# A change to a kernel

A Trainium2 kernel in raw Bass. Each change is traced through the code before it is run; then its result is given, and at the end why.

## The inputs

From the reference program:

~~~python
D_MODEL = 1024
BATCH = 1
SEQ = 1024
DEPTH = 2
DEC_BATCH = 8
DEC_SEQ = 1
PAST_LEN = 2048
PAGE_SIZE = 128
HEAD_DIM = 64
MIX_WIDTH = D_MODEL
N_HEADS = MIX_WIDTH // HEAD_DIM
H_A = N_HEADS // 2
H_B = N_HEADS - H_A
W_A = H_A * HEAD_DIM
W_B = H_B * HEAD_DIM
DILATED_PATTERNS = ((128, 1), (512, 4), (2048, 16))
WIN_MAX = max(w for w, _ in DILATED_PATTERNS)
BAND_BLOCK = 128
ROPE_THETA = 500000.0
ROT_DIM = HEAD_DIM // 4
MLSTM_CHUNK = 128
D_FF = 11 * D_MODEL // 4
CONV_W = 3
PLE_DIM = 256
RMS_EPS = 1e-6
NEG_INF = -1e30
IN_SPLITS = (W_A, 2 * W_A, 3 * W_A, 3 * W_A + W_B, 3 * W_A + 2 * W_B, 3 * W_A + 3 * W_B, 3 * W_A + 4 * W_B)
IN_COLS = 3 * W_A + 4 * W_B + 2 * H_B
kernel_name = 'dilated_mlstm_hybrid_step'
_drawn_inputs = setup_inputs
def setup_inputs(seed: int = 0) -> dict:
    key = jax.random.key(seed)
    ks = jax.random.split(key, 28)
    f32 = jnp.float32
    nrm = lambda k, shape, scale: jax.random.normal(k, shape, f32) * scale
    gain = lambda k, shape: 1.0 + 0.05 * jax.random.normal(k, shape, f32)
    w_buf = min(WIN_MAX, PAST_LEN)
    b_gates = jnp.concatenate([nrm(ks[10], (DEPTH, H_B), 0.1),
                               3.0 + 2.0 * jax.random.uniform(ks[11], (DEPTH, H_B), f32)], axis=-1)
    return {
        'x_prompt': nrm(ks[0], (BATCH, SEQ, D_MODEL), 1.0),
        'x_sample': nrm(ks[1], (DEC_BATCH, DEC_SEQ, D_MODEL), 1.0),
        'cache_win_k': nrm(ks[2], (DEPTH, DEC_BATCH, w_buf, H_A, HEAD_DIM), 1.0),
        'cache_win_v': nrm(ks[3], (DEPTH, DEC_BATCH, w_buf, H_A, HEAD_DIM), 1.0),
        'state_C': nrm(ks[4], (DEPTH, DEC_BATCH, H_B, HEAD_DIM, HEAD_DIM), 0.1),
        'state_n': nrm(ks[5], (DEPTH, DEC_BATCH, H_B, HEAD_DIM), 0.5),
        'state_m': nrm(ks[6], (DEPTH, DEC_BATCH, H_B), 0.5),
        'state_conv': nrm(ks[7], (DEPTH, DEC_BATCH, CONV_W - 1, D_FF), 1.0),
        'p_prompt': nrm(ks[8], (DEPTH, BATCH, SEQ, PLE_DIM), 1.0),
        'p_sample': nrm(ks[9], (DEPTH, DEC_BATCH, DEC_SEQ, PLE_DIM), 1.0),
        'norm_mix': gain(ks[12], (DEPTH, D_MODEL)),
        'w_in': nrm(ks[13], (DEPTH, D_MODEL, IN_COLS), D_MODEL ** -0.5),
        'q_norm': gain(ks[14], (DEPTH, HEAD_DIM)),
        'k_norm': gain(ks[15], (DEPTH, HEAD_DIM)),
        'b_gates': b_gates,
        'out_norm_a': gain(ks[16], (DEPTH, W_A)),
        'out_norm_b': gain(ks[17], (DEPTH, W_B)),
        'w_out': nrm(ks[18], (DEPTH, MIX_WIDTH, D_MODEL), MIX_WIDTH ** -0.5),
        'norm_ffn': gain(ks[19], (DEPTH, D_MODEL)),
        'w_up': nrm(ks[20], (DEPTH, D_MODEL, 2 * D_FF), D_MODEL ** -0.5),
        'conv_w': nrm(ks[21], (DEPTH, CONV_W, D_FF), CONV_W ** -0.5),
        'conv_b': nrm(ks[22], (DEPTH, D_FF), 0.02),
        'w_down': nrm(ks[23], (DEPTH, D_FF, D_MODEL), D_FF ** -0.5),
        'norm_ple': gain(ks[24], (DEPTH, D_MODEL)),
        'w_ple_gate': nrm(ks[25], (DEPTH, D_MODEL, D_MODEL), D_MODEL ** -0.5),
        'w_ple_proj': nrm(ks[26], (DEPTH, PLE_DIM, D_MODEL), PLE_DIM ** -0.5),
    }
def setup_inputs(seed=0):
    import zlib
    import numpy as np
    out = dict(_drawn_inputs(seed))
    spreads = {}
    factors = {'conv_b': 3.434, 'norm_ple': 4.709}
    for name, (base, spread) in spreads.items():
        noise = np.random.default_rng([zlib.crc32(name.encode()), seed]).standard_normal(out[name].shape)
        drawn = base * np.exp(spread * noise) if base else spread * noise
        out[name] = __import__('jax').numpy.asarray(drawn.astype(out[name].dtype))
    for name, factor in factors.items():
        out[name] = (out[name] * factor).astype(out[name].dtype)
    return out
~~~

## The kernel

This version passes the check below. Parts that the changes do not touch are left out, as marked.

~~~python
from contextlib import ExitStack
import math
import numpy as np
import concourse.bass as bass
from concourse import mybir
F32 = mybir.dt.float32
F32R = mybir.dt.float32r
I32 = mybir.dt.int32
ALU = mybir.AluOpType
ACT = mybir.ActivationFunctionType
AX = mybir.AxisListType
P = 128
# ... lines 13 to 16 left out
NB = 8
TOK = SEQ + NB
NT = SEQ // P
CH = TOK // 3
PAST = 2048
HD = 64
NH = 8
WA = NH * HD
PAIRS = NH // 2
# ... lines 26 to 29 left out
CW = 3
PLE = 256
EPS = 1e-6
SCALE = HD ** -0.5
# ... lines 34 to 41 left out
NVEC = 2 * NB + CW + 1
# ... lines 43 to 137 left out
ROUND = {3: (0, 0), 4: (0, 1), 5: (1, 0), 7: (1, 1)}
# ... lines 139 to 145 stand in the diff
    w_hi=NBLK, w_split=NBLK * PIECES, gemm_done=GEMM_ALL, vec_in=32, x_spilled=64, x_back0=16, x_back1=16, ygain_in=16, gout_in=32,
    split_hi=72, split_lo=72, sq_ready=72, sq_used=72, ss_ready=7, rstd_done=6, root_first=6, rcol_done=1,
    tile_first=6, tile_summed=6, gz_abs=1, gz_ln=1, lf_done=1, gates_read=9, z_done=72, qk_norm=12, qk_ssq=12, qk_rs=12, turned=40, q_evac=20, k_evac=20,
    s_ready=32, s_masked=64, p_done=64, t0_ready=64, t1_ready=32, pt0=64, pt1=32, o_ready=32, oc_done=32, ob_ready=32, o_read=32,
# ... lines 150 to 156 stand in the diff
    gate_read=66, conv_1=66, gelu_done=66, y_val=66, y_hi=66, y_lo=66, dn_read=264, p_in=32, pt_ready=9,
# ... lines 158 to 163 left out
def since(l):
    def at(sem, v):
        return sem, l * PER[sem.name] - FIRST.get(sem.name, 0) + v
    return at
class Steps:
    def __init__(self, eng, step):
        self.eng, self.step, self.n = eng, step, {}
    def __call__(self, ins, sem=None, wait=True):
        sem = self.step if sem is None else sem
        key = sem.name
        self.n[key] = self.n.get(key, 0) + 1
# ... lines 175 to 177 left out
def build(nc, A, O):
    with ExitStack() as ctx:
# ... lines 180 to 183 left out
        def shared(name, shape, before, stack=ctx):
# ... lines 185 to 188 left out
        lo, lof = shared("lo", [P, KT, TOK], "vectors")
# ... lines 190 to 192 left out
        ident = sb("ident", [P, P])
# ... lines 194 to 214 left out
        kvb = sb("kvb", [P, 4, WA], F32, mid)
# ... lines 216 to 240 left out
        mh = sb("mh", [P, 2, HD // 2], F32, mid)
# ... lines 242 to 256 left out
        ps = ctx.enter_context(nc.psum_tensor("ps", [P, 8, 512], F32))
# ... lines 258 to 260 left out
        Zd = nc.dram_tensor("z_scratch", [7, NB, WA], F32).ap()
# ... lines 262 to 279 left out
        z_done, qk_norm, qk_ssq, qk_rs, turned, q_evac, k_evac = [sem(n) for n in (
            "z_done", "qk_norm", "qk_ssq", "qk_rs", "turned", "q_evac", "k_evac")]
# ... lines 282 to 293 left out
        a_ready, sc_done, ws_done, n_ready, n_read, u_ready, c_upd, ct_ready, ct_done, c_stored = [sem(n) for n in (
            "a_ready", "sc_done", "ws_done", "n_ready", "n_read", "u_ready", "c_upd", "ct_ready", "ct_done", "c_stored")]
        zb_in, mz_in, mo_in = sem("zb_in"), sem("mz_in"), sem("mo_in")
        kq_used, st_ready, sp_max, sp_exp, pj_ready, pj_back, pj_done = [sem(n) for n in (
            "kq_used", "st_ready", "sp_max", "sp_exp", "pj_ready", "pj_back", "pj_done")]
# ... lines 299 to 313 left out
        ctx.enter_context(nc.allow_non_contiguous_dma(reason="small vectors"))
# ... lines 315 to 354 left out
            return early[32 * l + r:32 * l + r + n, 0:DFF]
# ... lines 356 to 366 stand in the diff
            if s >= 16:
                return lof[:, 4096 + (s - 16) * WA:4096 + (s - 15) * WA].rearrange("p (k n) -> p k n", k=4)
            return hif.rearrange("p (k n) -> p k n", k=KT)[:, 4 * (s % 2):4 * (s % 2) + 4, tok(s // 2)]
        def y_stage(t):
            if t < 2:
                return kvb[:, 2 * t:2 * t + 2, :].rearrange("p a c -> p (a c)")
# ... lines 373 to 377 left out
        def one_hot(h, n, g=0):
            return ident[32 * g:32 * g + NH, 32 * g + h:32 * g + h + 1].to_broadcast([NH, n])
# ... lines 380 to 382 left out
        def _(sp):
# ... lines 384 to 392 left out
            sp.dma_start(ident[:, :], A["c_ident"]).then_inc(ident_in, 16)
# ... lines 394 to 426 left out
            for l in range(DEPTH):
# ... lines 428 to 440 left out
                def store_pair(p):
                    z, h2, first = p % 2, p % PAIRS, 0 if p < PAIRS else 3
                    cols = slice(h2 * P, h2 * P + P)
                    if p < PAIRS:
                        sp.wait_ge(*at(qk_norm, 3 * (p + 1)))
                    sp.wait_ge(*at(z_done, (NT + 1) * (p + 1)))
                    for c in range(2):
                        sp.dma_start(Zd[first + c, :, cols], zt[0:NB, z, NT, c * P:(c + 1) * P]).then_inc(z_stored[z], 16)
                    vv = zt[0:NB, z, NT, VO:OG].rearrange("p (e d) -> p e d", e=2)[:, :, 0:HD]
                    sp.dma_start(Zd[first + 2, :, cols].rearrange("b (e d) -> b e d", e=2), vv).then_inc(z_stored[z], 16)
                    if p < PAIRS:
# ... lines 452 to 454 left out
                        for e in range(2):
                            a = VO + e * (HD + 1)
                            sp.dma_start(vo[:, :, 2 * h2 + e, :], zt[:, z, 0:NT, a:a + HD]).then_inc(z_stored[z], 16)
# ... lines 458 to 460 left out
                        sp.dma_start(vs[:, 2 * h2:2 * h2 + 2, :], vv).then_inc(z_stored[z], 16)
                def store_memory(q):
                    sp.wait_ge(*at(ct_done, q + 1))
                    cp = O["C_p"][l].rearrange("z h v k -> v (z h) k")
                    sp.dma_start(cp[:, 2 * q:2 * q + 2, :], cT[:, :].rearrange("v (h k) -> v h k", h=2)).then_inc(c_stored, 16)
                    npv = O["n_p"][l].rearrange("z h k -> (z h k)").rearrange("(q a) -> q a", a=1)
                    for e in range(2):
                        a = e * (HD + 1) + HD
                        sp.dma_start(npv[q * P + e * HD:q * P + (e + 1) * HD, :], Cst2[e * HD:(e + 1) * HD, q % 2, a:a + 1]).then_inc(c_stored, 16)
                def load_keys(i):
                    b, r = divmod(i, 3)
                    if i >= 2:
                        sp.wait_ge(*at(kq_used, i - 1))
                    if r == 0:
                        sp.dma_start(kvb[:, 2 + b % 2, :], Zd[0, b:b + 1, :].to_broadcast([P, WA])).then_inc(q_in[b % 2], 16)
                    sp.dma_start(kvb[:, i % 2, :], cached("cache_win_k", b, r)).then_inc(k_in[i % 2], 16)
# ... lines 477 to 483 left out
                def load_strips(t):
                    sp.wait_ge(*at(gemm_done, GEMM_IN + (NT + 1) * (2 * PAIRS - 1) + t + 1))
                    load_values(2 * t)
                    load_values(2 * t + 1)
# ... lines 488 to 509 left out
                for p in range(PAIRS, 2 * PAIRS - 1):
                    h2 = p % PAIRS
                    if p == PAIRS:
                        for z in range(2):
                            sp.wait_ge(*at(z_stored[z], stored_value(PAIRS - 2 + z)))
                        load_keys(0)
                        load_keys(1)
                        sp.wait_ge(*at(rows_done, 1))
                        for g in range(1, 4):
                            sp.dma_start(rowr[32 * g:32 * g + NH, :], rowr[0:NH, :]).then_inc(r_in, 16)
                        sp.dma_start(Gd[0], gz[0:NB, NT, 0:NH]).then_inc(mg_stored, 16)
# ... lines 521 to 531 stand in the diff
                            for j in range(2):
                                sp.dma_start(mg[x:P:2, j:j + 1], Gd[j].rearrange("b h -> (b h)").rearrange("(q a) -> q a", a=1)).then_inc(mz_in, 16)
                            sp.dma_start(mg[x:P:2, 2:3], A["state_m"][l].rearrange("b h -> (b h)").rearrange("(q a) -> q a", a=1)).then_inc(mz_in, 16)
                            sp.dma_start(mn[x:P:2, :], A["state_n"][l].rearrange("b h k -> (b h) k")).then_inc(mz_in, 16)
# ... lines 536 to 538 left out
                    sp.wait_ge(*at(o_exp, h2 + 1))
                    sp.dma_start(Zd[6, :, h2 * P:h2 * P + P], zt[0:NB, p % 2, NT, OG:ZW]).then_inc(z_stored[p % 2], 16)
                    sp.wait_ge(*at(yb_done, NT * (h2 + 1)))
                    yv = Yd[0:SEQ, p * P:p * P + P].rearrange("(t p) c -> p t c", p=P)
                    sp.dma_start(yv, yb[:, :, :]).then_inc(yb_stored[1], 16)
                    store_memory(h2)
                last = 2 * PAIRS - 1
# ... lines 546 to 553 stand in the diff
                sp.dma_start(mz[:, 2 * HD:2 * HD + 32], Zd[5].rearrange("b (r d) -> (b r) d", d=32)).then_inc(mz_in, 16)
                sp.dma_start(lof[:, 0:2048], A["state_C"][l].rearrange("b h (x v) k -> (b h x) (v k)", x=2)).then_inc(cst_in, 16)
# ... lines 556 to 558 left out
                sp.wait_ge(*at(rb_ready, 2 * PAIRS))
# ... lines 560 to 565 stand in the diff
                sp.dma_start(Zd[6, :, WA - P:WA], zt[0:NB, last % 2, NT, OG:ZW]).then_inc(z_stored[last % 2], 16)
                sp.wait_ge(*at(z_stored[1], stored_value(last)))
                sp.dma_start(mz[:, 2 * HD + 32:3 * HD], Zd[6].rearrange("b (r d) -> (b r) d", d=32)).then_inc(mo_in, 16)
# ... lines 569 to 573 left out
                sp.dma_start(O["C_s"][l].rearrange("b h (x v) k -> (b h x) (v k)", x=2), lof[:, 0:2048]).then_inc(cs_out, 16)
# ... lines 575 to 579 left out
                sp.dma_start(Hd.rearrange("b (r d) -> (b r) d", d=32), mh[:, 0, :]).then_inc(mh_stored, 16)
                sp.dma_start(Sd[1].rearrange("b (r d) -> (b r) d", d=32), mh[:, 1, :]).then_inc(mh_stored, 16)
# ... lines 582 to 638 left out
            sp.wait_ge(c_stored, DEPTH * PER["c_stored"])
# ... lines 640 to 688 left out
        def _(pe):
# ... lines 690 to 733 left out
            for t in range(5):
                turn_x(t)
                if t == 1:
                    n = DEPTH * 3 * KT
                    pe.wait_ge(gst_in, 16 * 3 * DEPTH)
                    nc.tensor.transpose(ps[:, 6, 0:n], gst_rows(0, n), ident[0:n, 0:n]).then_inc(vectors_turned, 1)
            pe.wait_ge(const_set, 7)
            pe.wait_ge(vectors_set, 1)
            for l in range(DEPTH):
                at = since(l)
                B = l * NBLK
                def products(p, first, last):
                    width = in_width(p)
                    for n in range(first, last):
                        t, k = divmod(n, KT)
                        i = p * (NT + 1) + t
                        if k == 0 and p:
                            if 1 <= p <= PAIRS and t == 1:
                                pe.wait_ge(*at(pt1, far(NU * (p - 1))))
                            else:
                                pe.wait_ge(*at(z_done, z_before(p, t)))
                        elif k == 0 and t >= 5:
                            pe.wait_ge(*at(z_done, t - 4 if t == 5 else t - 3))
# ... lines 757 to 786 left out
                def turn_qk(p):
                    pe.wait_ge(*at(z_done, (NT + 1) * p + NT))
# ... lines 789 to 835 left out
                def turn_back(p, qb):
                    pe.wait_ge(*at(oc_done, NT * p + qb + 1))
                    nc.tensor.transpose(ps[:, 6, P:2 * P], oa[:, :], ident[:, :]).then_inc(ob_ready, 1)
                pe.wait_ge(*at(tl_done, 0))
                for t in range(NT):
# ... lines 841 to 844 left out
                    elif l == 0 and t == 3:
                        turn_vectors()
                    elif t == 1:
# ... lines 848 to 850 left out
                pe.wait_ge(*at(z_done, 6))
# ... lines 852 to 856 left out
                pe.wait_ge(*at(z_done, NT))
                scores(0, 0)
                pe.wait_ge(*at(k_evac, 1))
                for p in range(PAIRS):
                    for u in range(NU):
# ... lines 862 to 864 left out
                        elif e and p + 1 < PAIRS:
# ... lines 866 to 897 left out
                def gate_rows():
                    for j in range(4):
                        for x in range(4):
                            t = 4 * (j % 2) + x
                            mm = nc.tensor.transpose(ps[0:NH, j, x * P:(x + 1) * P],
                                                     gz[:, t, (j // 2) * NH:(j // 2 + 1) * NH], ident[:, :])
                    mm.then_inc(gr_ready, 1)
                def gate_columns():
                    pe.wait_ge(*at(rows_done, 1))
                    for c in range(NT):
                        nc.tensor.transpose(ps[:, 4, c * NH:(c + 1) * NH], att[0:NH, c * P:(c + 1) * P],
                                            ident[0:NH, 0:NH])
                        mm = nc.tensor.transpose(ps[:, 4, 64 + c * NH:64 + (c + 1) * NH],
                                                 att[0:NH, 3 * SEQ + c * P:3 * SEQ + (c + 1) * P], ident[0:NH, 0:NH])
# ... lines 912 to 916 left out
                def turn_y(t):
# ... lines 918 to 925 left out
                    for k in range(KT):
                        mm = nc.tensor.transpose(ps[:, y_bank(t) + k // 4, (k % 4) * m:(k % 4 + 1) * m],
                                                 y_stage(t)[0:m, k * P:(k + 1) * P], ident[0:m, 0:m])
                    mm.then_inc(yt_ready, 1)
                for q in range(PAIRS):
# ... lines 931 to 935 left out
                    def kq(c):
# ... lines 937 to 941 left out
                                                  qT[r, c * P:(c + 1) * P], start=True, stop=True)
# ... lines 943 to 955 stand in the diff
                            nc.tensor.matmul(ps[0:HD, 6, :].rearrange("p (k n) -> p k n", k=4), pZ[:, a:a + HD], value_place(i), start=(i == 0), stop=(i == 23)).then_inc(v_used, 1)
# ... lines 957 to 963 left out
                    else:
# ... lines 965 to 975 stand in the diff
                    pe.wait_ge(*at(n_read, NT * q))
# ... lines 977 to 981 left out
                    next_products(done[1], done[2])
                    pe.wait_ge(*at(q_evac, turned_value(p, 1)))
                    pe.wait_ge(*at(k_evac, turned_value(p, 1)))
                    pe.wait_ge(*at(ct_done, q))
                    for j in range(2):
                        for e in range(2):
                            mm = nc.tensor.matmul(ps[:, ((0, 1), (2, 5))[e][j], :], one_hot(2 * q + e, P, 2 * e + j),
                                                  row_part(2 * e + j, j), start=True, stop=True)
# ... lines 990 to 994 left out
                    for c in range(NT):
# ... lines 996 to 1003 left out
                        mm.then_inc(u_ready, 1)
# ... lines 1005 to 1011 stand in the diff
                        for e in range(2):
# ... lines 1013 to 1020 left out
                                         Cst, start=False, stop=True).then_inc(n_ready, 1)
# ... lines 1022 to 1027 stand in the diff
                        turn_y(1)
                    pe.wait_ge(*at(c_upd, 9 * (q + 1)))
                    for e in range(2):
                        mm = nc.tensor.transpose(ps[0:HD, turned_bank(q), e * P:(e + 1) * P], Cst[:, e * (HD + 1):e * (HD + 1) + HD], ident[:, :])
                    mm.then_inc(ct_ready, 1)
                pe.wait_ge(*at(n_read, NT * PAIRS))
                def turn_embedding(t):
# ... lines 1035 to 1041 left out
                    for k in range(2):
                        mm = nc.tensor.transpose(ps[:, t % 2, k * m:(k + 1) * m], src[:, k * P:(k + 1) * P], ident[0:m, 0:m])
# ... lines 1044 to 1046 left out
                for c in range(3):
# ... lines 1048 to 1050 left out
                    for o in range(KT):
# ... lines 1052 to 1056 left out
                        elif j >= 3:
# ... lines 1058 to 1171 left out
        def _(act):
            do = Steps(act, act_step)
            def scale_block(g, first, last):
# ... lines 1175 to 1177 left out
                for k in range(first, last):
                    w = raw[:, s, k * 256:(k + 1) * 256]
                    do(nc.scalar.activation(w, w, ACT.Identity, scale=gout[:, k:k + 1]), wait=(k + 1 == last))
# ... lines 1181 to 1204 left out
            def high(l, i, c, k):
                n = (3 * l + i) * KT + k
                do(nc.scalar.activation(hi[:, k, col(c)], X[:, k, col(c)], ACT.Identity, scale=gains[:, n:n + 1]), split_hi, wait=False)
# ... lines 1208 to 1226 left out
            for l in range(DEPTH):
                at = since(l)
                B = l * NBLK
                def z_evac(p, t):
# ... lines 1231 to 1244 left out
                    do(nc.scalar.activation(zt[0:m, z, t, 0:2 * P], src[:, 0:2 * P], ACT.Identity, scale=r), wait=False)
                    if p >= PAIRS:
                        do(nc.scalar.activation(zt[0:m, z, t, OG:ZW], src[:, 3 * P:4 * P], ACT.Identity, scale=r), wait=False)
# ... lines 1248 to 1257 left out
                def thin_scale(p):
                    z, r = p % 2, rcol[0:NB, NT:NT + 1]
                    act.wait_ge(*at(tile_summed, THIN.index(p) + 1))
                    if p >= PAIRS:
                        og = zt[0:NB, z, NT, OG:ZW]
                        do(nc.scalar.activation(og, og, ACT.Identity, scale=r), wait=False)
                    qk = zt[0:NB, z, NT, 0:2 * P]
                    do(nc.scalar.activation(qk, qk, ACT.Identity, scale=r), wait=False)
# ... lines 1266 to 1279 left out
                def probabilities(p, u):
# ... lines 1281 to 1284 left out
                    do(nc.scalar.activation(s, s, ACT.Exp, scale=SCALE, bias=nm[:, g % 2:g % 2 + 1],
                                             accum_out=dsum[:, g // 2 % 3, g % 2:g % 2 + 1]), p_done, wait=False)
# ... lines 1287 to 1297 left out
                def head_root(p, x):
# ... lines 1299 to 1301 left out
                    do(nc.scalar.activation(qs36[:, 1, hc], qs36[:, 1, hc], ACT.Exp, scale=-0.5), qk_rs, wait=False)
# ... lines 1303 to 1311 left out
                for t in range(NT + 1):
# ... lines 1313 to 1317 left out
                    elif t == NT - 1:
# ... lines 1319 to 1321 left out
                for p in range(PAIRS):
                    for u in range(NU):
# ... lines 1324 to 1335 left out
                        elif p + 1 < PAIRS:
# ... lines 1337 to 1345 left out
                        if p == 0 and u == 9:
                            act.wait_ge(*at(gz_abs, 1))
                            do(nc.scalar.activation(gt[:, :, :], gt[:, :, :], ACT.Exp, scale=-1.0))
                            do(nc.scalar.activation(gt[:, :, :], gt[:, :, :], ACT.Ln, bias=one1[:, :]), gz_ln)
                def output_gates(p):
                    act.wait_ge(*at(z_done, (NT + 1) * (p + 1)))
                    own = [zt[:, p % 2, 0:NT, OG:ZW], zt[0:NB, p % 2, NT, OG:ZW]]
                    for og in own:
                        do(nc.scalar.activation(og, og, ACT.Exp, scale=-1.0), wait=(og is own[1]))
                    for og in own:
                        do(nc.scalar.activation(og, og, ACT.Ln, bias=one1[0:og.shape[0], :]), wait=(og is own[1]))
                    for og in own:
                        do(nc.scalar.activation(og, og, ACT.Exp, scale=-1.0), o_exp if og is own[1] else None, wait=False)
                def output_squares(q, c):
                    act.wait_ge(*at(n_read, NT * q + c + 1))
                    do(nc.scalar.activation(oa[:, :], yb[:, c, :], ACT.Square, accum_out=ysq[:, q, c:c + 1]), ysq_done)
                def y_root_first(n, first, end):
                    own = slice(NT + 1 + first, NT + 1 + end)
                    act.wait_ge(*at(yr_sum, n))
                    do(nc.scalar.activation(yrs[:, own], ssq[:, own], ACT.Ln, scale=1.0 / WA, bias=eps[:, :]))
                    do(nc.scalar.activation(yrs[:, own], yrs[:, own], ACT.Exp, scale=-0.5), yr_first)
                def y_first(t):
# ... lines 1368 to 1370 left out
                    do(nc.scalar.activation(y, y, ACT.Identity, scale=yrs[:, t:t + 1]), ya_done, wait=False)
                for q in range(PAIRS):
# ... lines 1373 to 1381 left out
                    if q == 0:
# ... lines 1383 to 1385 left out
                        do(nc.scalar.activation(em[:, :, :], ps[:, 4, 64:128].rearrange("p (c h) -> p c h", c=NT), ACT.Exp, scale=-1.0), em_done)
# ... lines 1387 to 1393 left out
                    for c in range(NT):
                        do(nc.scalar.activation(att[:, 2 * SEQ + c * P:2 * SEQ + (c + 1) * P], ps[:, 3 + c // 4, (c % 4) * P:(c % 4 + 1) * P],
                                                ACT.Exp, bias=mpb[:, q, c:c + 1]), iw_done if c == NT - 1 else None, wait=False)
                    next_tiles(done[1], done[2])
                    for c in range(NT):
                        if c % 4 == 0:
                            act.wait_ge(*at(rm_done, 2 * q + c // 4 + 1))
                        for e in range(2):
                            d = att[:, e * SEQ + c * P:e * SEQ + (c + 1) * P]
                            h = 2 * q + e
# ... lines 1404 to 1411 stand in the diff
                        if c == 3 and q + 1 < PAIRS:
                            output_gates(p)
# ... lines 1414 to 1419 stand in the diff
                            scale_block(n + c // 4, 0, KT // 2)
                        elif q == 2 and c in (2, 5):
# ... lines 1422 to 1428 stand in the diff
                            scale_block(n + c // 5, 0, KT)
                        elif q + 1 == PAIRS and c == 4:
                            round_block(n, True)
                        elif q + 1 == PAIRS and c == 6:
# ... lines 1433 to 1436 left out
                        elif q + 1 == PAIRS and c == 7:
# ... lines 1438 to 1459 left out
                for c in range(3):
                    for o in range(KT):
# ... lines 1462 to 1472 left out
                        if c == 1:
                            if o == 0:
                                act.wait_ge(*at(c_stored, 48 * PAIRS))
# ... lines 1476 to 1561 left out
        def _(dve):
# ... lines 1563 to 1595 left out
            def row_square(t):
# ... lines 1597 to 1599 left out
                do(v.tensor_tensor_reduce(out=sums[0:rows(t), :], in0=x, in1=x, scale=1.0, scalar=0.0, op0=ALU.mult, op1=ALU.add,
                                          accum_out=yrs[0:rows(t), t:t + 1]), x_sum_v)
# ... lines 1602 to 1621 left out
            for l in range(DEPTH):
# ... lines 1623 to 1625 left out
                def norm_squares(p, x):
                    w = slice(3 * x, 3 * x + 3)
                    dve.wait_ge(*at(z_done, (NT + 1) * p + 3 * x + 3))
# ... lines 1629 to 1675 left out
                for t in range(NT + 1):
# ... lines 1677 to 1682 left out
                    elif t == NT - 1:
# ... lines 1684 to 1711 left out
                def masked(p, u):
# ... lines 1713 to 1722 left out
                    do(v.tensor_tensor_reduce(out=s, in0=src, in1=mask[:, SEQ - n:SEQ], scale=1.0, scalar=-3e38,
                                              op0=ALU.add, op1=ALU.max, accum_out=mx[:, e:e + 1]))
                    do(v.tensor_scalar(nm[:, g % 2:g % 2 + 1], mx[:, e:e + 1], -SCALE, None, ALU.mult), s_masked, wait=False)
# ... lines 1726 to 1745 left out
                for p in range(PAIRS):
                    for u in range(NU):
                        if u + 1 < NU:
                            masked(p, u + 1)
                        elif p + 1 < PAIRS:
# ... lines 1751 to 1770 left out
                        elif p == 0 and u == 12:
                            dve.wait_ge(*at(gz_ln, 1))
                            do(v.tensor_tensor(out=f, in0=f, in1=gt[:, :, :], op=ALU.subtract), lf_done)
                        elif u == 14:
                            y_squares(p, rowr[:, :], slice(0, 4))
# ... lines 1776 to 1788 stand in the diff
                    dve.wait_ge(*at(sp_exp, 1))
                    do(v.reciprocal(small[:, 12:13], small[:, 11:12]))
                    do(v.tensor_scalar(sm, sm, small[:, 12:13], None, ALU.mult), pj_ready)
                    do(v.tensor_scalar(sv[:, 0, :], zb[:, 2, :], sm[:, 384:385], None, ALU.mult))
                def sample_turned():
                    dve.wait_ge(*at(pj_back, 1))
                    dve.wait_ge(*at(pz_set, 1))
                    for r in range(3):
                        src = ps[:, 7, r * HD:(r + 1) * HD].rearrange("p (b h) -> p b h", b=NB)
                        own = lof[:, 5632 + r * WA:5632 + r * WA + NB * (HD + NH)].rearrange("p (b x) -> p b x", b=NB)[:, :, 0:NH]
                        do(v.tensor_copy(own, src), pj_done if r == 2 else None, wait=False)
# ... lines 1800 to 1802 left out
                def memory_gates():
                    dve.wait_ge(*at(mz_in, 208))
                    do(v.tensor_tensor(out=mg[:, 5:6], in0=lf_, in1=m0_, op=ALU.add))
                    do(v.tensor_tensor(out=m1_, in0=mg[:, 5:6], in1=ig_, op=ALU.max))
                    do(v.tensor_tensor(out=mg[:, 7:8], in0=mg[:, 5:6], in1=m1_, op=ALU.subtract))
                    do(v.tensor_tensor(out=mg[:, 8:9], in0=ig_, in1=m1_, op=ALU.subtract))
                    do(v.tensor_scalar(mg[:, 9:10], m1_, -1.0, None, ALU.mult), sc_exp_in)
                    do(v.tensor_scalar(mk, mk, SCALE, None, ALU.mult))
                    do(v.tensor_tensor(out=mt[:, :], in0=mq, in1=mk, op=ALU.mult))
                    do(v.tensor_reduce(out=mg[:, 12:13], in_=mt[:, :], axis=AX.X, op=ALU.add))
                    do(v.tensor_tensor(out=mt[:, :], in0=mq, in1=mn[:, :], op=ALU.mult))
                    do(v.tensor_reduce(out=mg[:, 13:14], in_=mt[:, :], axis=AX.X, op=ALU.add))
                def memory_keys():
                    dve.wait_ge(*at(sc_exp, 1))
                    do(v.tensor_tensor(out=mg[:, 12:13], in0=mg[:, 12:13], in1=ws_, op=ALU.mult))
                    do(v.scalar_tensor_tensor(out=mg[:, 13:14], in0=mg[:, 13:14], scalar=iw_, in1=mg[:, 12:13], op0=ALU.mult, op1=ALU.add))
                    do(v.scalar_tensor_tensor(out=mg[:, 14:15], in0=mg[:, 13:14], scalar=-1.0, in1=em_, op0=ALU.mult, op1=ALU.max))
                    do(v.tensor_tensor(out=mg[:, 13:14], in0=mg[:, 13:14], in1=mg[:, 14:15], op=ALU.max))
                    do(v.reciprocal(mg[:, 13:14], mg[:, 13:14]))
# ... lines 1822 to 1832 stand in the diff
                    do(v.tensor_scalar(mk, mk, ws_, None, ALU.mult))
                    do(v.scalar_tensor_tensor(out=mn[:, :], in0=mn[:, :], scalar=iw_, in1=mk, op0=ALU.mult, op1=ALU.add))
                    do(v.tensor_tensor(out=Ct, in0=mv.unsqueeze(2).to_broadcast([P, 32, HD]), in1=mk.unsqueeze(1).to_broadcast([P, 32, HD]), op=ALU.mult))
                    do(v.scalar_tensor_tensor(out=Cs, in0=Cs, scalar=iw_, in1=Ct, op0=ALU.mult, op1=ALU.add), mem_done)
# ... lines 1837 to 1859 left out
                for q in range(PAIRS):
# ... lines 1861 to 1891 left out
                    def queries_scaled():
# ... lines 1893 to 1897 left out
                        if q > 1:
                            dve.wait_ge(*at(c_stored, 48 * (q - 1)))
# ... lines 1900 to 1902 left out
                    def prepare(c):
# ... lines 1904 to 1910 left out
                        do(v.scalar_tensor_tensor(out=ws, in0=kz, scalar=SCALE, in1=dmat[:, :, c, P - 1:P].to_broadcast([P, 2, HD]),
# ... lines 1912 to 1914 left out
                        do(v.scalar_tensor_tensor(out=scs, in0=ps[:, 0:2, 0:P], scalar=SCALE,
# ... lines 1916 to 1933 left out
                    def store_turned():
                        if q:
                            dve.wait_ge(*at(c_stored, 48 * q))
# ... lines 1937 to 1939 left out
                    def sample_keys(i):
                        b, r = divmod(i, 3)
                        dve.wait_ge(*at(k_in[i % 2], 16 * (i // 2 + 1)))
                        dve.wait_ge(*at(q_in[b % 2], 16 * (b // 2 + 1)))
                        kv = kvb[:, i % 2, :]
                        do(v.tensor_tensor(out=kv, in0=kv, in1=kvb[:, 2 + b % 2, :], op=ALU.mult))
                        do(v.tensor_reduce(out=sall[:, r, b, :], in_=kv.rearrange("p (h d) -> p h d", h=NH), axis=AX.X, op=ALU.add), kq_used)
# ... lines 1947 to 1949 left out
                    dve.wait_ge(*at(yb_stored[1], 16 * p))
# ... lines 1951 to 1956 stand in the diff
                                prepare(c + 1)
                            else:
                                tile_sum(p + 1)
# ... lines 1960 to 1980 stand in the diff
                                normalise(t)
# ... lines 1982 to 2056 left out
                def up_step(i, n):
# ... lines 2058 to 2060 left out
                    bias = cvec[:, l, f, 2 * NB + CW:NVEC]
# ... lines 2062 to 2071 left out
                    do(v.tensor_scalar(y, w[:, 2:CH + 2], tap[2], bias, ALU.mult, ALU.add))
# ... lines 2073 to 2176 left out
def constants():
    f = np.float32
    ident = np.eye(P, dtype=f)
# ... lines 2180 to 2214 left out
~~~

## The check

Each version is built for the chip and then run in the instruction-level simulator with its race detector on. The run must end, and the outputs must be finite and agree with the reference within bounds. A version can fail by a data race, a semaphore race, a deadlock, NaN or inf, wrong values, a read of memory that it has not written, or a refusal by the build. The simulator fills memory that was never written with NaN and refuses most reads of bytes that still belong to an earlier tile. The race detector takes semaphore waits and drains, with what follows from them, as order. Queue order serves between TensorE's matmuls and transposes, except in the row-tile case below; on another engine it does not order a compute instruction's write after an earlier compute instruction's read, whatever the distance. It also counts as data races, when nothing orders them, two engines on one PSUM bank and 32-partition quadrant, reads included; two matmuls from different row tiles of one tiling mode into one bank and quadrant; and two Pool instructions in which different Q7 cores both read or both write the same 16 partitions, the cores being counted from each operand's start partition. A wait on an engine's compute instruction covers its earlier compute instructions. Most reads of SBUF or PSUM bytes last written under another tensor's name are refused, padding included.

## Change 1, to the kernel above

~~~diff
--- before.py
+++ after.py
@@ -139,7 +139,10 @@
 def y_bank(t):
     return 2 if t % 2 or t == NT else 0
 EARLY = 26
-STRIPS = {2: (0, 1, 2), 3: (3,), 4: (4,), 5: (5,), 7: (6, 7)}
+KEYS = (0, 1, 3, 4, 6, 7, 9, 10, 12)
+def keys_of(q, c):
+    return range(12 * q + KEYS[c], 12 * q + KEYS[c + 1]) if q < 2 else ()
+VALUES = (0, 3, 6, 10, 14, 18, 21, 24, 24)
 def tiles(first, last):
     return [t for t in range(NT + 1) if first < KT * (t + 1) <= last]
 PER = dict(
@@ -150,7 +153,7 @@
     o_exp=4, ysq_done=32, yb_done=32, ya_rs=1, ya_done=8, pz_set=1, yb_stored0=64, yb_stored1=112, z_stored0=384, z_stored1=384, gr_ready=1, rows_done=1, iw_done=4, gc_ready=1,
     uc_done=1, em_done=1, mg_stored=48, r_in=48, ib_ready=4, rb_ready=8, rm_done=8, d_done=64,
     yr_sum=2, yr_first=2, a_ready=32, sc_done=32, ws_done=32, n_ready=32, n_read=32, u_ready=32, c_upd=36, ct_ready=4, ct_done=4,
-    c_stored=192, zb_in=48, mz_in=208, mo_in=16, kq_used=24, st_ready=1, sp_max=1, sp_exp=1, pj_ready=1, pj_back=1, pj_done=1,
+    c_stored=192, zb_in=48, mz_in=208, mo_in=16, kq_used=24, st_ready=1, sp_max=2, sp_exp=1, pj_ready=1, pj_back=1, pj_done=1,
     k_in0=192, k_in1=192, v_in0=96, v_in1=96, v_in2=96, v_in3=96, q_in0=64, q_in1=64, v_used=24, so_done=1,
     sc_exp_in=1, sc_exp=1, sa_done=1, sa_stored=16, mem_done=1, mh_stored=32, cst_in=16, cs_out=16, cst_out=32,
     ys_in=48, yt_ready=9, yn_done=9, yh_done=18, yl_done=18, yst_in0=32, yst_in1=32, yst_in2=32, yst_in3=32, wo_done=24,
@@ -356,11 +359,11 @@
         def gst_rows(a, n=KT):
             return early[a:a + n, DFF:DFF + P]
         Cs, Ct = [lof[:, j * 2048:(j + 1) * 2048].rearrange("p (v k) -> p v k", k=HD) for j in (0, 1)]
-        sm = lof[0:HD, 7168:7168 + 385]
+        sm = kvb[0:HD, 0, 0:385]
         pZ = lof[:, 5632:5632 + 3 * WA]
         sown = kT[0:HD, 0:WA].rearrange("p (h d) -> p h d", h=NH)
-        zb = lof[0:HD, 7760:7760 + 3 * HD].rearrange("p (s d) -> p s d", s=3)
-        small = lof[0:HD, 7960:7960 + 16]
+        zb = kvb[0:HD, 1, 0:3 * HD].rearrange("p (s d) -> p s d", s=3)
+        small = kvb[0:HD, 2, 0:16]
         sall = att[:, 3840:3840 + 3 * HD].rearrange("p (r b h) -> p r b h", r=3, b=NB)
         def value_place(i):
             s = i % 19
@@ -521,11 +524,15 @@
                         sp.dma_start(Gd[1], gz[0:NB, NT, NH:2 * NH]).then_inc(mg_stored, 16)
                         m_row = att[0:NH, 3 * SEQ + SEQ - 1:4 * SEQ]
                         sp.dma_start(O["m_p"][l].rearrange("z h -> h z"), m_row).then_inc(mg_stored, 16)
-                    for i in range(max(2, NT * h2), NT * (h2 + 1)):
-                        load_keys(i)
-                        if h2 == PAIRS - 2:
-                            for t in STRIPS.get(i - NT * h2, ()):
-                                load_strips(t)
+                    if h2 < 2:
+                        for i in range(max(2, 12 * h2), 12 * (h2 + 1)):
+                            load_keys(i)
+                    else:
+                        sp.wait_ge(*at(kq_used, 3 * NB))
+                        for j in range(3):
+                            sp.dma_start(zb[:, j, :], Zd[j].rearrange("b (h d) -> (b h) d", d=HD)).then_inc(zb_in, 16)
+                        for t in range(NT):
+                            load_strips(t)
                     if h2 == 1:
                         sp.wait_ge(*at(mg_stored, 48))
                         for x in range(2):
@@ -546,8 +553,6 @@
                 sp.wait_ge(*at(gemm_done, GEMM_OUT))
                 sp.wait_ge(*at(z_stored[0], stored_value(last - 1)))
                 sp.wait_ge(*at(z_stored[1], stored_value(last - 2) + 48))
-                for j in range(3):
-                    sp.dma_start(zb[:, j, :], Zd[j].rearrange("b (h d) -> (b h) d", d=HD)).then_inc(zb_in, 16)
                 for x in range(2):
                     for j in range(2):
                         sp.dma_start(mz[x:P:2, j * HD:(j + 1) * HD], Zd[3 + j].rearrange("b (h d) -> (b h) d", d=HD)).then_inc(mz_in, 16)
@@ -560,6 +565,8 @@
                 sp.dma_start(heads[:, :], A["c_heads"]).then_inc(ygain_in, 16)
                 sp.wait_ge(*at(yb_stored[0], 16 * PAIRS))
                 sp.wait_ge(*at(yb_stored[1], 16 * last))
+                sp.wait_ge(*at(pj_back, 1))
+                sp.wait_ge(*at(pj_done, 1))
                 for t in range(3):
                     load_y(t)
                 sp.wait_ge(*at(o_exp, PAIRS))
@@ -943,13 +950,14 @@
                         mm.then_inc(a_ready, 1)
                     def sample_turn():
                         pe.wait_ge(*at(pj_ready, 1))
+                        pe.wait_ge(*at(z_done, 2 * PAIRS * (NT + 1)))
                         for r in range(3):
                             mm = nc.tensor.transpose(ps[:, 7, r * HD:(r + 1) * HD], sm[:, r * P:(r + 1) * P], ident[0:HD, 0:HD])
                         mm.then_inc(pj_back, 1)
                     def sample_values(c):
-                        if c == 3:
+                        if c == 0:
                             pe.wait_ge(*at(pj_done, 1))
-                        for i in range(*((0, 5, 10, 18, 24, 24)[c - 3:c - 1])) if c >= 3 else ():
+                        for i in range(VALUES[c], VALUES[c + 1]):
                             b, r = divmod(i, 3)
                             a = r * WA + b * HD
                             pe.wait_ge(*at(v_in[i // 6], 96))
@@ -965,11 +973,6 @@
                         next_products(0, 6)
                         pe.wait_ge(*at(c_upd, 9 * q))
                     turn_qk(p)
-                    if q + 1 == PAIRS:
-                        pe.wait_ge(*at(kq_used, 3 * NB))
-                        for r in range(3):
-                            mm = nc.tensor.transpose(ps[0:HD, 6, r * P:(r + 1) * P], sall[:, r, :, :].rearrange("p b h -> p (b h)"), ident[:, :])
-                        mm.then_inc(st_ready, 1)
                     done = (6, 10, 14) if q else (EARLY, EARLY + 2, EARLY + 4)
                     next_products(done[0], done[1])
                     pe.wait_ge(*at(r_in, 48))
@@ -1005,7 +1008,12 @@
                         pe.wait_ge(*at(sc_done, g + 1))
                         if q + 1 == PAIRS and c + 1 < NT:
                             kq(c + 1)
-                        if q + 1 == PAIRS and c == 2:
+                        if q + 2 == PAIRS and c == 0:
+                            pe.wait_ge(*at(kq_used, 3 * NB))
+                            for r in range(3):
+                                mm = nc.tensor.transpose(ps[0:HD, 0, (r + 1) * P:(r + 2) * P], sall[:, r, :, :].rearrange("p b h -> p (b h)"), ident[:, :])
+                            mm.then_inc(st_ready, 1)
+                        if q + 1 == PAIRS and c == 0:
                             sample_turn()
                         if c >= 2:
                             pe.wait_ge(*at(n_read, g - 1))
@@ -1022,6 +1030,8 @@
                         if q + 1 == PAIRS:
                             sample_values(c)
                         elif c + 1 < NT:
+                            if q + 2 == PAIRS and c == 0:
+                                pe.wait_ge(*at(sp_max, 1))
                             kq(c + 1)
                     if q + 1 == PAIRS:
                         pe.wait_ge(*at(n_read, NT * PAIRS - 1))
@@ -1404,8 +1414,6 @@
                             do(nc.scalar.activation(d, d, ACT.Exp, bias=uc[:, c, h:h + 1]), d_done, wait=False)
                     next_tiles(done[2], ahead_b(q, 0))
                     if q + 1 == PAIRS:
-                        act.wait_ge(*at(sp_max, 1))
-                        do(nc.scalar.activation(sm, sm, ACT.Exp, scale=SCALE, bias=small[:, 10:11], accum_out=small[:, 11:12]), sp_exp)
                         output_gates(p)
                     for c in range(NT):
                         next_tiles(ahead_b(q, c), ahead_b(q, c + 1))
@@ -1414,6 +1422,9 @@
                         if c:
                             output_squares(q, c - 1)
                         n = B + 2 * (p + 2)
+                        if q + 2 == PAIRS and c == 2:
+                            act.wait_ge(*at(sp_max, 2))
+                            do(nc.scalar.activation(sm, sm, ACT.Exp, scale=SCALE, bias=small[:, 10:11], accum_out=small[:, 11:12]), sp_exp)
                         if q < 2 and c == 2:
                             round_pair(p + 2)
                         elif q == 2 and c in (1, 4):
@@ -1422,7 +1433,7 @@
                             scale_block(n + c // 5, KT // 2, KT)
                         elif q == 2 and c in (3, 6):
                             round_block(n + c // 6, True)
-                        if q + 1 == PAIRS and c == 2:
+                        if q + 1 == PAIRS and c == 1:
                             act.wait_ge(*at(sc_exp_in, 1))
                             do(nc.scalar.activation(mg[:, 7:10], mg[:, 7:10], ACT.Exp), sc_exp)
                         elif q + 1 == PAIRS and c in (3, 5):
@@ -1776,13 +1787,14 @@
                 outputs_copied(PAIRS - 1, NT - 1)
                 outputs(PAIRS - 1, NT - 1)
                 y_squares(PAIRS - 1, rowr[:, :], slice(4, NT))
+                def sample_scores():
+                    dve.wait_ge(*at(st_ready, 1))
+                    do(v.tensor_copy(sm[:, 0:384], ps[0:HD, 0, P:P + 384]), sp_max)
                 def sample_max():
                     dve.wait_ge(*at(zb_in, 48))
                     do(v.tensor_tensor(out=sv[:, 0, :], in0=zb[:, 0, :], in1=zb[:, 1, :], op=ALU.mult))
                     do(v.tensor_reduce(out=small[:, 4:5], in_=sv[:, 0, :], axis=AX.X, op=ALU.add))
                     do(v.tensor_scalar(sm[:, 384:385], small[:, 4:5], float(np.log(3.0) / SCALE), None, ALU.add))
-                    dve.wait_ge(*at(st_ready, 1))
-                    do(v.tensor_copy(sm[:, 0:384], ps[0:HD, 6, 0:384]))
                     do(v.tensor_reduce(out=small[:, 4:5], in_=sm, axis=AX.X, op=ALU.max))
                     do(v.tensor_scalar(small[:, 10:11], small[:, 4:5], -SCALE, None, ALU.mult), sp_max)
                 def sample_weights():
@@ -1822,11 +1834,13 @@
                     dve.wait_ge(*at(cst_in, 16))
                     do(v.tensor_tensor(out=Ct, in0=Cs, in1=mq.unsqueeze(1).to_broadcast([P, 32, HD]), op=ALU.mult))
                 def memory_output():
-                    h, y = mh[:, 0, :], mh[:, 1, :]
+                    h = mh[:, 0, :]
                     do(v.tensor_reduce(out=h, in_=Ct, axis=AX.X, op=ALU.add))
                     do(v.tensor_scalar(h, h, iw_, None, ALU.mult))
                     do(v.scalar_tensor_tensor(out=h, in0=mv, scalar=mg[:, 12:13], in1=h, op0=ALU.mult, op1=ALU.add))
                     do(v.tensor_scalar(h, h, mg[:, 13:14], None, ALU.mult))
+                def memory_gated():
+                    h, y = mh[:, 0, :], mh[:, 1, :]
                     dve.wait_ge(*at(mo_in, 16))
                     do(v.tensor_tensor(out=y, in0=h, in1=mo, op=ALU.mult))
                 def memory_update():
@@ -1951,6 +1965,8 @@
                     for c in range(NT):
                         if last and c + 1 < NT:
                             prepare(c + 1)
+                        if q + 2 == PAIRS and c == 0:
+                            sample_scores()
                         finish(c)
                         if not last:
                             if c + 1 < NT:
@@ -1960,21 +1976,25 @@
                                 store_turned()
                             if q == 0 and c == 1:
                                 rsqrt(yrs[:, 0:NT], yt2[:, 0:NT], ssq[:, 0:NT], WA, ya_rs)
-                            sample_keys(NT * q + c)
+                            for i in keys_of(q, c):
+                                sample_keys(i)
+                            if q + 2 == PAIRS and c == 1:
+                                sample_max()
+                            elif q + 2 == PAIRS and c == 3:
+                                sample_weights()
                         elif c == 0:
-                            sample_max()
+                            sample_turned()
                         elif c == 1:
-                            sample_weights()
+                            memory_gates()
                         elif c == 2:
-                            sample_turned()
-                            memory_gates()
+                            memory_keys()
                         elif c == 3:
-                            memory_keys()
+                            memory_output()
                         elif c == 4:
-                            memory_output()
+                            memory_update()
                         elif c == 5:
                             y_sums(0, 5)
-                            memory_update()
+                            memory_gated()
                         elif c == 6:
                             y_root(1, 0, 5)
                             for t in range(3):
~~~

### Trace

1. Hunks in order.
- `STRIPS` is replaced by `KEYS`, `keys_of` and `VALUES`.
- `PER["sp_max"]` goes from 1 to 2.
- `sm`, `zb` and `small` move from `lof` to `kvb` slots 0, 1 and 2.
- SP loads all keys at h2 = 0 and 1. `zb` moves to h2 = 2, where all eight strip pairs now follow it. The old `zb` load goes, and two waits appear before `load_y`.
- PE: `sample_turn` moves to q=3, c=0 with a `z_done` wait. `sample_values` starts at c=0. The score transposes move from bank 6 at q=3 to bank 0, columns 128:512, at q=2, c=0, and `kq(1)` then waits on `sp_max`.
- ACT: the softmax Exp moves to q=2, c=2, and the memory Exp to q=3, c=1.
- DVE: `sample_scores` is split off, `memory_output` is split into `memory_output` and `memory_gated`, and the stages are moved earlier, with `memory_update` at c=4 and `memory_gated` at c=5.

2. Do the key counts close? `keys_of(0,0)` is range(0,1), `keys_of(0,3)` is range(4,6) and `keys_of(0,7)` is range(10,12). For q=1 the last is range(22,24). SP loads 0 and 1, then 2..11 at h2=0 and 12..23 at h2=1. `load_keys(11)` waits for `kq_used` 10, which is reached at c=6. `load_keys(23)` waits for 22, reached after i=21 at q=1, c=6. `load_keys(12)` comes after `store_memory(0)`, which waits for `ct_done` 1. DVE runs `store_turned()` at q=0, c=7, before any need for key 12. Totals stay at 24, and by the waits just traced no cycle arises here.

3. Is `kvb` free for its new tenants? SP waits `kq_used, 3 * NB` before writing `zb` in slot 1, so every DVE key read is over. `sm` in slot 0 is written by `sample_scores` after `st_ready`, which PE posts after its own `kq_used` 24. `small` in slot 2 is written after the `zb_in` wait, downstream of the same count. All four slots held key or query data earlier, and the DVE waited on `k_in` and `q_in` for them. The source rows Zd[0..2] come from pairs 0..3, and SP waited on both `z_stored` semaphores at p == PAIRS.

4. When does `kvb` become `y_stage`? `load_y(0)` and `load_y(1)` cover slots 0..3. The last readers are `sample_weights`, which reads `sm[:, 384:385]`, `zb[:, 2, :]` and `small[:, 12:13]`, then the PE transposes of `sm` (`pj_back`). The DVE posts `pj_done` later. SP now waits for both; that overlap is covered.

5. Bank 0 at q=2, c=0. `prepare` reads `ps[:, 0:2, 0:P]`. PE waits `sc_done, g + 1` with g=16, so that read has finished. The transposes then fill columns 128:512 on partitions 0..63, and DVE copies them after `st_ready`. Could `kq(1)` meet the copy? PE waits `at(sp_max, 1)` first. On DVE, `sample_scores()` precedes `finish(0)` and `prepare(1)`, so it does not wait on `kq(1)`. PE issues its `u_ready` and `n_ready` work without waiting on the copy. Both the bank conflict and the cycle are ruled out.

6. Softmax chain at q=2: `sample_max` at c=1 posts the second `sp_max`. ACT at c=2 waits for 2 and writes `sm` and `small[:, 11:12]`. DVE at c=3 waits `sp_exp`. ACT reaches c=2 using results of DVE up to c=1 or 2, not c=3. SP issues `zb` before its strip waits, so `zb_in` 48 arrives. With PER 2, the second layer's thresholds are 3 and 4, as required.

7. q=3, c=0: PE runs `kq(1)`, then `sample_turn`, which waits `pj_ready` (posted at q=2) and `z_done` 72. ACT passes `output_gates(7)` on the same count before its c loop, so 72 is reachable, and bank 7's evacuations are behind it. `u_ready` and `n_ready` for c=0 follow, and only then `sample_values(0)` waits `pj_done`. DVE does `prepare(1)`, `finish(0)`, `sample_turned`. The waits unwind. The write of `pZ` in `lof` is still behind `pz_set`.

8. Value trips: VALUES gives 0..2 at c=0, 10..13 at c=3, 21..23 at c=6, none at c=7, 24 in all. i=18 at c=5 waits `v_in[3]` for loads 18..23. Place 23 % 19 is 4, freed by i=4 at c=1. The loads from 16 upward are in omitted SP lines. Bank 6 had the old score transposes before c=0. Now `pj_done` and `ct_done` order earlier DVE reads, and the evacuation waits order the others.

9. Memory chain: `memory_gates` at c=1 waits `mz_in` 208, which SP supplies before waiting on `pj_done`, and c=0 already supplies `pj_done`. ACT posts `sc_exp` at c=1, and `memory_keys` uses it at c=2. There is no cycle.

10. What did `mem_done` cover? Formerly `memory_output` at c=4 wrote both `mh[:, 0, :]` and, after `mo_in`, `y = mh[:, 1, :]`. `memory_update` followed at c=5 and its last instruction posted `mem_done`, so that increment covered both halves of `mh`. Now `memory_update()` is at c=4 and `do(v.tensor_tensor(out=y, in0=h, in1=mo, op=ALU.mult))` is at c=5, behind `dve.wait_ge(*at(mo_in, 16))`. That instruction carries no named semaphore.

11. Who reads `mh[:, 1, :]`? SP does: `sp.dma_start(Sd[1]..., mh[:, 1, :]).then_inc(mh_stored, 16)`, after the `mo_in` load and the `C_s` store. The waits on lines 569 to 573 and 575 to 579 are left out and unchanged. The `C_s` store needs `mem_done`, which can now be met before `mo_in` has even completed. SP issues the `mo` DMA, but issuing it does not show that it has completed: by the Trainium skill's page "DMA: Bandwidth & Descriptors", only its completion semaphore at the full increment shows that the data has landed, and here it is the DVE that waits for `mo_in`. If no DVE event later than `mem_done` stands behind the waits there, SP may read `mh[:, 1, :]` while or before the DVE writes it. An omitted wait on a DVE event after the gating, or on another engine's event issued behind such a wait, would close this.

12. Does anything printed close it? `mo_in` is waited for by DVE, not visibly by SP. `yb_stored` and `pj_done` are earlier than c=5. `rb_ready` and `o_exp` are earlier too. The first half, `mh[:, 0, :]`, stays covered, since `memory_output` at c=3 precedes `memory_update`. The gated half is uncovered on the printed lines.

13. Weighing: the key, bank 0, `kvb` and softmax moves all close. The store of `mh[:, 1, :]` has lost the completion that `mem_done` gave it, and no replacement is visible. The forecast is a data race between the DVE write of `mh[:, 1, :]` and SP's DMA read. In the first layer the same fault could also show as unwritten data, but the missing order is the fault itself. Omitted SP waits leave room for a pass.

Verdict before the run: it fails with a data race (chance of passing: 30 in 100).

### Result

The version passed the check. It also gave the right result on a Trainium2 chip.

## Why change 1 passed

A near version failed with a data race:

~~~text
PsumBankConflict: PSUM bank conflict (core 0): DVE READ(ps) and the earlier PE WRITE(ps) both use PSUM bank 0, partitions 0-31, and nothing orders them: the earlier instruction is PE instruction #2670 and engine DVE is only synchronized with PE instructions through #2667.
Prior Instruction I-6614 :  PE Matmult out=[dt.float32@ps_set+384:[[4096, 64], [1, 128]]] in=[dt.float32@ident_set:[[128, 128], [1, 128]], dt.float32@att_set+3968:[[4096, 128], [1, 64]]] start_tensor_calc=True stop_tensor_calc=True is_transpose=True tile_size=(128, 64) tile_position=(0, 0)  update:S[st_ready]++1
[cut]
~~~

From that version to this one (the hunks that bear on the fault; 3 others are left out):

~~~diff
--- before.py
+++ after.py
@@ -1011,4 +1009,9 @@
                         if q + 1 == PAIRS and c + 1 < NT:
                             kq(c + 1)
+                        if q + 2 == PAIRS and c == 0:
+                            pe.wait_ge(*at(kq_used, 3 * NB))
+                            for r in range(3):
+                                mm = nc.tensor.transpose(ps[0:HD, 0, (r + 1) * P:(r + 2) * P], sall[:, r, :, :].rearrange("p b h -> p (b h)"), ident[:, :])
+                            mm.then_inc(st_ready, 1)
                         if q + 1 == PAIRS and c == 0:
                             sample_turn()
@@ -1028,10 +1031,7 @@
                             sample_values(c)
                         elif c + 1 < NT:
+                            if q + 2 == PAIRS and c == 0:
+                                pe.wait_ge(*at(sp_max, 1))
                             kq(c + 1)
-                        if q + 2 == PAIRS and c == 0:
-                            pe.wait_ge(*at(kq_used, 3 * NB))
-                            for r in range(3):
-                                mm = nc.tensor.transpose(ps[0:HD, 0, (r + 1) * P:(r + 2) * P], sall[:, r, :, :].rearrange("p b h -> p (b h)"), ident[:, :])
-                            mm.then_inc(st_ready, 1)
                     if q + 1 == PAIRS:
                         pe.wait_ge(*at(n_read, NT * PAIRS - 1))
@@ -1788,4 +1788,7 @@
                 outputs(PAIRS - 1, NT - 1)
                 y_squares(PAIRS - 1, rowr[:, :], slice(4, NT))
+                def sample_scores():
+                    dve.wait_ge(*at(st_ready, 1))
+                    do(v.tensor_copy(sm[:, 0:384], ps[0:HD, 0, P:P + 384]), sp_max)
                 def sample_max():
                     dve.wait_ge(*at(zb_in, 48))
@@ -1793,6 +1796,4 @@
                     do(v.tensor_reduce(out=small[:, 4:5], in_=sv[:, 0, :], axis=AX.X, op=ALU.add))
                     do(v.tensor_scalar(sm[:, 384:385], small[:, 4:5], float(np.log(3.0) / SCALE), None, ALU.add))
-                    dve.wait_ge(*at(st_ready, 1))
-                    do(v.tensor_copy(sm[:, 0:384], ps[0:HD, 0, P:P + 384]))
                     do(v.tensor_reduce(out=small[:, 4:5], in_=sm, axis=AX.X, op=ALU.max))
                     do(v.tensor_scalar(small[:, 10:11], small[:, 4:5], -SCALE, None, ALU.mult), sp_max)
@@ -1965,4 +1966,6 @@
                         if last and c + 1 < NT:
                             prepare(c + 1)
+                        if q + 2 == PAIRS and c == 0:
+                            sample_scores()
                         finish(c)
                         if not last:
~~~

The change could most easily have broken in PSUM bank 0 at q=2, c=0. The score transposes fill columns 128:512 there, while DVE's `prepare` reads `ps[:, 0:2, 0:P]` in the same bank. The rule is the checker's own, named in the message: unordered accesses by two engines to one bank and 32-partition quadrant conflict, even in disjoint columns. The Trainium skill's page on PSUM states the same by bank and quadrant.

In the near version the transposes followed `kq(1)`. DVE was therefore synchronized only through PE #2667, while PE #2670, the transpose that posts `st_ready`, also wrote bank 0. The DVE read is likely the one in `prepare(1)`, which needs only `kq(1)`.

The passing version closes both sides. The transposes stand after `pe.wait_ge(*at(sc_done, g + 1))`, so the read in `prepare(0)` is over. `pe.wait_ge(*at(sp_max, 1))` then holds `kq(1)` until `sample_scores()` has copied the bank out. DVE runs that copy before `finish(0)` and `prepare(1)`, so the wait forms no cycle.

The trace in hindsight. Step 13 went wrong. Step 10 is right that, in DVE order, the old increment "covered both halves of `mh`", but step 13 goes on to say the store "has lost the completion that `mem_done` gave it". That `mem_done` guards the store of `mh[:, 1, :]` was assumed; no printed line ties the two.

The printed code ties `mem_done` to the update of `Cs`, the bytes that the `C_s` store sends out, and that instruction still carries it. The run, with its race detector on, shows that the read of `mh[:, 1, :]` is ordered after `memory_gated`. Which wait does this is not printed. Steps 11 and 12 admitted that gap, yet step 13 ranked it as the likely fault. The passing version does not have this second fault.

Step 5 was right on the real risk: its value g=16, the `sc_done` wait and the `sp_max` wait all recount correctly. The key and value counts in steps 2 and 8 also hold. Step 7 has one order wrong: in the printed loop `mm.then_inc(u_ready, 1)` stands before the `sc_done` wait, so `u_ready` for c=0 comes before `sample_turn`, not after it. This does not affect its conclusion that the waits unwind.

To carry over. When work by another engine is moved into a PSUM bank that a pipeline still uses, check both ends by bank and quadrant: the wait for the last read before it, and the wait that holds the next write until the copy is out. When an instruction moves past a semaphore's increment, call it uncovered only if none of the consumer's waits, directly or through other engines, covers the instruction in its new place.
